# A change to a kernel

A Trainium2 kernel in raw Bass. Each change is traced through the code before it is run; then its result is given, and at the end why.

## The inputs

From the reference program:

~~~python
D_MODEL = 1024
BATCH = 1
SEQ = 256
DEPTH = 1
N_HEADS = 16
N_KV_GROUPS = 4
HEADS_PER_GROUP = N_HEADS // N_KV_GROUPS
D_QK = 96
D_V = 64
CMP_BLOCK = 32
CMP_STRIDE = 16
CMP_HIDDEN = 256
SLC_BLOCK = 64
SLC_TOPN = 16
SLC_QUERY_BLOCK = 64
WINDOW = 512
WIN_QUERY_BLOCK = 128
ATTN_SCALE = D_QK ** -0.5
FORCE_BONUS = 1e6
N_BUCKETS = 32
MAX_DISTANCE = 128
CONV_CHANNELS = D_MODEL
CONV_WIDTH = 31
PEER_HEADS = 8
PEER_NKEYS = 128
PEER_EXPERTS = PEER_NKEYS * PEER_NKEYS
PEER_DQ = 256
PEER_TOPK = 16
PEER_TOKEN_BLOCK = 128
Q_COLS = N_HEADS * D_QK
K_COLS = N_KV_GROUPS * D_QK
V_COLS = N_KV_GROUPS * D_V
NSA_GATE_COLS = 3 * N_HEADS
GLU_COLS = 2 * CONV_CHANNELS
MERGE_COLS = 2 * D_MODEL
IN_SPLITS = (Q_COLS, K_COLS, K_COLS, K_COLS, V_COLS, V_COLS, V_COLS, NSA_GATE_COLS, GLU_COLS, MERGE_COLS)
IN_COLS = sum(IN_SPLITS)
NORM_EPS = 1e-6
NEG_INF = -1e30
kernel_name = 'hybrid_nsa_conformer_peer_block'
~~~

The reference program's inputs, by name, type and shape:

~~~text
x: float32 [1, 256, 1024]
c: float32 [1, 1024]
w_ada: float32 [1, 1024, 6144]
b_ada: float32 [1, 6144]
g_pre_mix: float32 [1, 1024]
g_post_mix: float32 [1, 1024]
g_pre_ffn: float32 [1, 1024]
g_post_ffn: float32 [1, 1024]
rel_table: float32 [32, 16]
w_in: float32 [1, 1024, 7600]
cmp_w1k: float32 [1, 3072, 256]
cmp_w2k: float32 [1, 256, 96]
cmp_pos_k: float32 [1, 32, 96]
cmp_w1v: float32 [1, 2048, 256]
cmp_w2v: float32 [1, 256, 64]
cmp_pos_v: float32 [1, 32, 64]
w_attn_out: float32 [1, 1024, 1024]
conv_w: float32 [1, 31, 1, 1024]
conv_b: float32 [1, 1024]
conv_ln_g: float32 [1, 1024]
conv_ln_b: float32 [1, 1024]
w_conv_out: float32 [1, 1024, 1024]
w_out: float32 [1, 1024, 1024]
peer_wq: float32 [1, 1024, 2048]
peer_subkeys: float32 [1, 8, 2, 128, 128]
peer_u: float32 [1, 16384, 1024]
peer_v: float32 [1, 16384, 1024]
~~~

## The kernel

This version passes the check below. Parts that the changes do not touch are left out, as marked.

~~~python
from contextlib import ExitStack
import numpy as np
import concourse.bass as bass
from concourse import mybir
F32 = mybir.dt.float32
I32 = mybir.dt.int32
U32 = mybir.dt.uint32
ALU = mybir.AluOpType
ACT = mybir.ActivationFunctionType
AX = mybir.AxisListType.X
P = 128
D = 1024
DT = D // P
SEQ = 256
TT = SEQ // P
# ... lines 16 to 21 left out
CMP_ST = 16
# ... lines 23 to 33 left out
NK = 128
# ... lines 35 to 40 left out
RING = 8
# ... lines 42 to 51 left out
T_GLU, T_MERGE, T_QUAD, T_VC, T_V, T_CO, T_AO, T_OUT, T_WQ, TILES = 0, 16, 32, 53, 55, 63, 71, 79, 87, 103
# ... lines 53 to 59 left out
STEPS = [(m, (0,)) for m in range(6)]
# ... lines 61 to 72 left out
    order, place, before, seen = list(range(SOON)), [], [], {}
# ... lines 74 to 86 left out
    place, turn, prior, last = [], [], [], {}
# ... lines 88 to 93 left out
        last[s] = n
    return place, turn, prior
SLOT, TURN, PRIOR = tile_places()
def used(n):
    return n + 1 if n < T_WQ else T_WQ + 1 + WQ_ORDER.index(n - T_WQ)
OUT_BANK = (2, 6)
MERGE_BANK = [4, 0, 1, 5] + [4, 5] * 2
MERGE_BANK_BEFORE = [max((q for q in range(n) if MERGE_BANK[q] == MERGE_BANK[n]), default=-1)
# ... lines 102 to 123 left out
def build(nc, a, out):
    ctx = ExitStack()
    with ctx:
# ... lines 127 to 145 left out
        subk = kT_[:, D:D + 2 * PH * NK].rearrange("p (m k) -> p m k", k=NK)
# ... lines 147 to 151 left out
        sig = sb("sig", [P, 2 * DT, SEQ])
        first_ada = [adaw[:, s, :] for s in range(8)] + [sig[:, 4 * s:4 * s + 4, :].rearrange("p a b -> p (a b)") for s in range(4)]
        first_ada += [arena[:, s, :] for s in range(4)]
        h2 = sig[:, 8:16, :].rearrange("p a b -> p (a b)").rearrange("p (t d) -> p t d", t=TT)
        tb = arena[:, 8:12, :].rearrange("p a b -> p (a b)").rearrange("p (h t) -> p h t", h=HEADS)
        sc = sb("sc", [P, 4096])
        scratch = [sc[:, D:2 * D], yf[:, 0:D]]
        sworks = [v[:, 0:256].rearrange("p (m k) -> p m k", k=NK) for v in scratch]
# ... lines 160 to 162 left out
        rows = [sc[:, 2 * D:3 * D], sc[:, 3 * D:4 * D], sig[:, 12:16, :].rearrange("p a b -> p (a b)"),
                V[:, :, :].rearrange("p a b -> p (a b)")]
        query = qT[:, 0:4, :]
        h2T = qT[:, 4:12, :]
        xs = sc[:, 0:2048].rearrange("p (t d) -> p t d", t=TT)
        ohr = sc[0:BUCKETS + 1, 2048:2560]
        cact = sc[:, 3072:4096]
        turn = sc[:, 2560:2816].rearrange("p (t c) -> p t c", t=TT)
        rcols = sc[:, 2816:3072]
        kcA, kcB, vcAB = (sc[:, 1024 * i:1024 * i + 1024] for i in range(3))
        kcBv = sc[:, 1024:3072]
        ssb = sc[:, :].rearrange("p (t m k) -> p t m k", t=TT, k=NK)
        pair = sb("pair", [P, 2 * D])
        S = pair[:, :].rearrange("p (u b t) -> p u b t", u=4, b=2)
# ... lines 177 to 182 stand in the diff
        scaled = [sc[:, 1024:2048], sc[:, 1024:2048]]
        spare = sb("spare", [P, 2 * D])
        PcT = spare[:, 1024:1280].rearrange("p (u t) -> p u t", u=2)
        htok = spare[:, 0:256].rearrange("p (u n) -> p u n", u=2)
        tbc = spare[:, 512:512 + TT * HEADS * NCMP].rearrange("p (t h n) -> p t h n", t=TT, h=HEADS)
        more = sb("more", [P, 5, D])
        w1v = more[:, 0:4, :].rearrange("p a b -> p (a b)").rearrange("p (l n) -> p l n", n=HID)
        rowat = [qk[:, 3 * D:5 * D]]
# ... lines 191 to 193 left out
        rowat += [pair[:, :], spare[:, :], qk[:, 5 * D:7 * D], qk[:, 0:2 * D]]
        tile_at = [ring[:, i, :] for i in range(RING)]
        tile_at += [arena[:, i, :] for i in (8, 9, 10, 11, 4, 5, 6, 7)]
        tile_at += [spare[:, 0:D], spare[:, D:2 * D], V[:, :, :].rearrange("p a b -> p (a b)"),
                    pair[:, 0:D], pair[:, D:2 * D], *(more[:, i, :] for i in range(5)), yf[:, D:2 * D]]
# ... lines 199 to 205 left out
        vec4 = sb("vec4", [P, 4, DT])
# ... lines 207 to 227 left out
        ident = sb("ident", [P, P])
        ones = sb("ones", [P, P])
# ... lines 230 to 234 left out
        std = sb("std", [P, 8])
        rstd = sb("rstd", [P, 8])
# ... lines 237 to 256 left out
        pb = ctx.enter_context(nc.psum_tensor("pb", [P, 8, 512], F32))
        s_x, s_c, s_cols, s_tbl, s_oh, s_small = (sem(n) for n in
                                                  ("x_in", "c_in", "cols_in", "table_in", "onehot_in", "small_in"))
        p_ao = sem("p_ao")
# ... lines 261 to 267 left out
        ring_used, ada_used = sem("ring_used"), sem("ada_used")
        v_sc, v_p, v_pc, a_o = sem("v_sc"), sem("v_p"), sem("v_pc"), sem("a_o")
        g_const, g_rowok, g_chain = sem("g_const"), sem("g_rowok"), sem("g_chain")
        a_c, a_ss, a_std, a_rev = (sem(n) for n in ("a_c", "a_ss", "a_std", "a_rev"))
        a_evac, a_v, a_gk, a_hk, a_kc, a_gv, a_hv, a_vc, a_stdc, a_z = (
            sem(n) for n in ("a_evac", "a_v", "a_gk", "a_hk", "a_kc", "a_gv", "a_hv", "a_vc", "a_stdc", "a_z"))
        p_tk, p_tv, w1v_in = sem("p_tk"), sem("p_tv"), sem("w1v_in")
        a_cexp, a_exp, a_pt, a_pct, a_h2T, a_q, a_wexp = (
            sem(n) for n in ("a_cexp", "a_exp", "a_pt", "a_pct", "a_h2T", "a_q", "a_wexp"))
        a_s = sem("a_s")
        a_turn, a_gl, a_dg = sem("a_turn"), sem("a_gl"), sem("a_dg")
        p_rev, p_xT, p_mean, p_var, p_hk, p_kc, p_hv, p_vc = (
            sem(n) for n in ("p_rev", "p_xT", "p_mean", "p_var", "p_hk", "p_kc",
                             "p_hv", "p_vc"))
        p_cs, p_s, p_t, p_ct, p_o, p_h2T, p_sc, p_out, p_q = (
            sem(n) for n in ("p_cs", "p_s", "p_t", "p_ct", "p_o", "p_h2T",
                             "p_sc", "p_out", "p_q"))
        v_chain, v_xs, v_hT, v_y, v_pos, v_sq, v_yn, v_zb = (
            sem(n) for n in ("v_chain", "v_xs", "v_hT", "v_y", "v_pos", "v_sq", "v_yn", "v_zb"))
        v_cs, v_csub, v_mx, v_m, v_x2, v_h2 = (
            sem(n) for n in ("v_cs", "v_csub", "v_mx", "v_m", "v_x2",
# ... lines 289 to 296 left out
        v_h2T = sem("v_h2T")
# ... lines 298 to 310 left out
        def _(sp):
# ... lines 312 to 325 left out
            def load(n):
                if PRIOR[n] >= 0:
                    sp.wait_ge(ring_used, used(PRIOR[n]))
# ... lines 329 to 332 left out
                if n == T_WQ + WQ_AT - 1:
                    sp.wait_ge(ring_used, T_WQ)
                sp.dma_start(tile_at[SLOT[n]], a["w_stream"][n]).then_inc(ring_in[SLOT[n]], 16)
# ... lines 336 to 354 left out
        def _(g):
# ... lines 356 to 358 left out
            nc.gpsimd.memset(ones[:, :], 1.0 / D).then_inc(g_const, 1)
# ... lines 360 to 399 left out
            for n in range(TT * NE):
# ... lines 401 to 409 left out
                if n in ATTN_FREE:
                    g.wait_ge(ring_used, T_AO + ATTN_FREE[n])
                if n == MERGED_FREE:
                    g.wait_ge(v_m, TT * DT // 2)
                if n == HALF_FREE:
                    g.wait_ge(ring_used, T_OUT + 4)
                if n == OUT_FREE:
                    g.wait_ge(ring_used, T_WQ)
                if n == LATE:
                    g.wait_ge(ring_used, TILES)
# ... lines 420 to 428 left out
        def _(pe):
            mm = nc.tensor.matmul
# ... lines 431 to 448 left out
            def column_tile(bank, tile, src, ready=None, count=lambda k: k + 1):
                w = tile_at[SLOT[tile]]
                pe.wait_ge(ring_in[SLOT[tile]], 16 * TURN[tile])
                for k in range(DT):
                    if ready is not None:
                        pe.wait_ge(ready, count(k))
                    last = mm(pb[:, bank, 0:SEQ], w[:, k * P:(k + 1) * P], src[:, k, :],
                              start=(k == 0), stop=(k == DT - 1))
                last.then_inc(ring_used, 1)
# ... lines 458 to 463 left out
            for k in range(DT):
# ... lines 465 to 471 left out
                last.then_inc(ring_used, 1)
# ... lines 473 to 475 left out
            mm(pb[0:HEADS, 4, :], table[:, :], ohr, start=True, stop=True).then_inc(p_rev, 1)
            projection(13, T_V)
            def token_tile(k, tile, src, banks, width):
                w = ring[:, SLOT[tile], :]
                pe.wait_ge(ring_in[SLOT[tile]], 16 * TURN[tile])
# ... lines 481 to 485 left out
                last.then_inc(ring_used, 1)
            pe.wait_ge(v_vec, 4)
            nc.tensor.transpose(pb[0:4 * DT, 7, 256:256 + P], vec4[:, :, :].rearrange("p v j -> p (v j)"),
                                ident[:, :]).then_inc(p_vec, 1)
            pe.wait_ge(v_ys, 1)
            mm(pb[:, 4, 0:SEQ], ones[:, :], tmp[:, 0:SEQ], start=True, stop=True).then_inc(p_mean, 1)
            pe.wait_ge(a_evac, evacuated(T_V - 3))
            for k in range(DT):
                token_tile(k, T_V + k, hT, (0, 2), VHALF)
                if k == 5:
                    pe.wait_ge(v_sq, 1)
                    mm(pb[:, 4, SEQ:2 * SEQ], ones[:, :], tmp[:, SEQ:2 * SEQ], start=True, stop=True).then_inc(p_var, 1)
# ... lines 498 to 500 left out
            for n in range(3 * CMP_L // 4):
                l = n // 3 * 4 + n % 3
                src = kcA if l < CMP_ST else kcBv
# ... lines 504 to 540 left out
            def cmp_scores_turned(gi):
                pe.wait_ge(a_cqk, gi + 1)
                nc.tensor.transpose(pb[:, 6 + (gi + 1) % 2, P:2 * P], scT, ident[:, :]).then_inc(p_cs, 1)
            def cmp_transposes(gi):
# ... lines 545 to 549 left out
                nc.tensor.transpose(pb[:, 5, 0:P], Scp[:, :, :].rearrange("p h n -> p (h n)"), ident[:, :]).then_inc(p_ct, 1)
            def scores(n):
# ... lines 552 to 554 left out
                mm(pb[:, n % 2, 0:2 * keys], qT[0:DQK, h, tt * P:(tt + 1) * P], kT[0:DQK, g, 1:3, 0:keys],
                   start=True, stop=True).then_inc(p_s, 1)
            def transposes(n):
# ... lines 558 to 563 left out
                for b in range(2):
                    for kb in range(tt + 1):
                        o = (b * (tt + 1) + kb) * P
                        last = nc.tensor.transpose(pb[:, 2 + n % 2, o:o + P], S[:, n % 4, b, kb * P:(kb + 1) * P],
                                                   ident[:, :])
                last.then_inc(p_t, 1)
            def values(gi, piece):
                tt, g = group_of(gi)
                def sides(v, table, final):
                    for odd in range(2):
                        last = mm(pb[odd * DV:(odd + 1) * DV, 6 + gi % 2, 0:2 * P].rearrange("p (a t) -> p a t", t=P), v,
# ... lines 575 to 577 left out
                if piece == 0:
# ... lines 579 to 582 left out
                    for hh in range(REP):
                        mm(pb[hh % 2 * DV:(hh % 2 + 1) * DV, 6 + gi % 2, hh // 2 * P:(hh // 2 + 1) * P], vc4[:, g, hh, :],
                           PcT[:, gi % 2, :], start=(hh < 2), stop=False, skip_group_check=True)
                pe.wait_ge(a_pt, REP * (gi + 1))
                products = [(b, kb) for b in range(2) for kb in range(tt + 1)]
                mine = products[piece:piece + 1] if tt else products[piece - 1:piece] if piece else []
                for b, kb in mine:
                    last = sides(V[:, kb, (b * GROUPS + g) * DV:(b * GROUPS + g + 1) * DV],
# ... lines 591 to 607 stand in the diff
                    if k == 0:
                        pe.wait_ge(ring_in[SLOT[T_CO + j]], 16 * TURN[T_CO + j])
                        pe.wait_ge(v_zb, j)
                    last = mm(pb[:, 4, 0:SEQ], ring[:, SLOT[T_CO + j], k * P:(k + 1) * P], y[:, k, :],
                              start=(k == 0), stop=(k == DT - 1))
                    if k == DT - 1:
                        last.then_inc(ring_used, 1)
            pe.wait_ge(a_hv, 1)
            for g in range(GROUPS):
                for k in range(2):
                    for hh in range(REP):
                        last = mm(pb[hh * 32:hh * 32 + NCMP, 5, 256 + g * DV:256 + (g + 1) * DV],
# ... lines 620 to 622 left out
            for n in range(NU + 2):
# ... lines 624 to 640 left out
                if n == NU:
                    pe.wait_ge(a_o, GROUPS)
                    pe.wait_ge(v_zb, DT)
                    attention_out_half(0, 0)
                    attention_out_half(0, 1)
                if n == NU + 1:
                    pe.wait_ge(v_mx, 2 * NU)
                    attention_out_half(0, 2)
            pe.wait_ge(a_pct, GROUPS * TT)
            attention_out_half(0, 3)
            for piece in range(REP):
                values(GROUPS * TT - 1, piece)
            for j in range(4, DT):
                attention_out_half(0, j)
            def out_part(t, k, hfs=(0, 1)):
                tile = T_OUT + k
                if 0 in hfs:
                    pe.wait_ge(v_m, (t * DT + k) // 2 + 1)
                    if t == 0:
                        pe.wait_ge(ring_in[SLOT[tile]], 16 * TURN[tile])
                for hf in hfs:
# ... lines 662 to 673 stand in the diff
                t, i = divmod(c, CPT)
                for e in range(CH):
                    n = c * CH + e
                    pe.wait_ge(row_in[PLACE[n]], landed(n))
                    pe.wait_ge(a_dg, n + 1)
                    for hf in range(2):
                        last = mm(pb[:, 4 + 2 * t + hf, :], diag[:, c % DEEP, e, :],
                                  rowat[PLACE[n]][:, D + hf * 512:D + (hf + 1) * 512],
                                  start=(i == 0 and e == 0), stop=False, skip_group_check=True)
                    last.then_inc(p_row_used, 1)
            def subkey_scores(i):
                m, ts = STEPS[i]
                pe.wait_ge(a_q, i + 1)
                if i >= 2:
                    pe.wait_ge(a_s, i - 1)
                for t in ts:
                    last = mm(pb[:, 2 + i % 2, t * NK:(t + 1) * NK], query[:, i % 4, t * P:(t + 1) * P],
                              subk[:, m, :], start=True, stop=True)
                last.then_inc(p_sc, 1)
            def query_columns(i):
                m, ts = STEPS[i]
                if i >= 2:
                    pe.wait_ge(a_q, i - 1)
                if len(ts) == TT:
# ... lines 698 to 710 stand in the diff
                for k in range(DT):
# ... lines 712 to 726 stand in the diff
            query_columns(2)
            query_columns(3)
            subkey_scores(2)
            subkey_scores(3)
            for k in range(4, DT):
                out_part(1, k).then_inc(ring_used, 1)
            expert_chunk(0)
            query_columns(4)
            expert_chunk(1)
# ... lines 736 to 743 stand in the diff
                if c == 2:
                    subkey_scores(6)
                    query_columns(7)
                if c + 5 < len(STEPS):
# ... lines 748 to 751 left out
        def _(act):
# ... lines 753 to 760 left out
            fn(cact, pb[:, 0:2, :].rearrange("p a b -> p (a b)"), ACT.Copy, scale=float(D)).then_inc(a_c, 1)
            act.wait_ge(a_ss, TT)
            fn(std[:, 0:TT], ss[:, 0:TT], ACT.Sqrt, scale=1.0 / D, bias=eps[:, :]).then_inc(a_std, 1)
            for b in range(4):
                if b == 2:
                    act.wait_ge(p_xT, 4)
                    fn(rcols, pb[:, 2, 0:SEQ], ACT.Copy).then_inc(a_xh, 1)
                act.wait_ge(p_xT, b + 2 + b // 2)
                fn(y[:, 2 * b:2 * b + 2, :], pb[:, 4 + b, :].rearrange("p (a t) -> p a t", a=2),
                   ACT.Copy).then_inc(a_xh, 1)
            for k in range(DT):
                act.wait_ge(v_hT, k + 1)
                fn(hT[:, k, :], hT[:, k, :], ACT.Identity, bias=shift[:, k:k + 1]).then_inc(a_hT, 1)
            def evac(n, dst, func):
                act.wait_ge(ring_used, max(n + 1, ROUND))
                fn(dst, pb[:, n if n < ROUND else n % 4, 0:SEQ], func).then_inc(a_evac, 1)
            for n in range(T_MERGE):
                j = n // 2
                if n % 2 == 0:
                    evac(n, upad[:, j, PADT:PADT + SEQ], ACT.Copy)
                else:
                    evac(n, y[:, j, :], ACT.Sigmoid)
                if n == 13:
                    act.wait_ge(p_rev, 1)
                    fn(revsb, pb[0:HEADS, 4, :], ACT.Copy, scale=1.0 / SCALE).then_inc(a_rev, 1)
# ... lines 786 to 791 left out
            for n in range(T_QUAD, T_VC):
                quad, i = divmod(n - T_QUAD, 3)
                act.wait_ge(ring_used, n + 1)
                fn(head_columns(quad, i)[0:DQK, :], pb[0:DQK, n % 4, 0:SEQ], ACT.Copy).then_inc(a_evac, 1)
                fn(head_columns(quad, 3)[i * BLK:(i + 1) * BLK, :], pb[DQK:P, n % 4, 0:SEQ], ACT.Copy).then_inc(a_evac, 1)
            for n in range(T_VC, T_V):
                act.wait_ge(ring_used, n + 1)
                for hf in range(2):
                    for to in range(2):
                        fn(vcT[to * DV:(to + 1) * DV, 2 * (n - T_VC) + hf, :], pb[hf * DV:(hf + 1) * DV, n % 4, 0:SEQ],
                           ACT.Copy).then_inc(a_evac, 1)
            act.wait_ge(p_vec, 1)
            fn(vrow[:, :], pb[0:4 * DT, 7, 256:256 + P], ACT.Copy).then_inc(a_vec, 1)
            for half, src in enumerate((kcA, kcB)):
                act.wait_ge(v_pos, half + 1)
                for i in range(3):
                    fn(src[DQK:P, i::4], src[i * BLK:(i + 1) * BLK, 3::4], ACT.Copy).then_inc(a_pack, 1)
            act.wait_ge(p_var, 1)
            fn(stdc[:, :], pb[:, 4, SEQ:2 * SEQ], ACT.Sqrt, bias=eps[:, :]).then_inc(a_stdc, 1)
            act.wait_ge(ring_used, T_CO)
            for t in range(TT):
                fn(V[:, t, 0:VHALF], pb[:, 2 * t, 0:VHALF], ACT.Copy).then_inc(a_v, 1)
                fn(V[:, t, VHALF:512], pb[:, 2 * t + 1, 0:512 - VHALF], ACT.Copy).then_inc(a_v, 1)
            act.wait_ge(v_yn, 1)
            for j in range(DT):
                fn(y[:, j, :], y[:, j, :], ACT.Silu, scale=cols[:, C_LG + j:C_LG + j + 1],
                   bias=cols[:, C_LB + j:C_LB + j + 1]).then_inc(a_z, 1)
# ... lines 819 to 825 left out
            fn(hidk[:, :, 0:NCG], pb[:, 6, 0:P].rearrange("p (a b) -> p a b", a=2)[:, :, 0:NCG],
               ACT.Copy).then_inc(a_hk, 1)
            act.wait_ge(p_tv, 1)
            fn(hidv[:, :, :], pb[:, 5, 0:P].rearrange("p (a b) -> p a b", a=2), ACT.Copy).then_inc(a_hv, 1)
            act.wait_ge(p_kc, 1)
            act.wait_ge(g_rowok, 5)
            fn(kcT[:, 0:NCG], pb[0:DQK, 6, 256:256 + NCG], ACT.Copy).then_inc(a_kc, 1)
            def cmp_scores_out(gi):
                act.wait_ge(p_cqk, gi + 1)
                act.wait_ge(p_cs, gi)
                fn(scT, pb[:, 6 + (gi + 1) % 2, 0:P], ACT.Copy).then_inc(a_cqk, 1)
            cmp_scores_out(0)
            act.wait_ge(p_vc, 1)
            for hh in range(REP):
                fn(vc4[hh * 32:hh * 32 + NCMP, :, hh, :],
                   pb[hh * 32:hh * 32 + NCMP, 5, 256:256 + GROUPS * DV].rearrange("p (g d) -> p g d", g=GROUPS),
                   ACT.Copy).then_inc(a_vc, 1)
            def exps(n):
                tt, h, g, hh, keys = unit_keys(n)
                for b in range(2):
                    act.wait_ge(v_mx, 2 * n + b + 1)
                    fn(S[:, n % 4, b, 0:keys], S[:, n % 4, b, 0:keys], ACT.Exp, scale=-1.0, bias=nm[:, n % 2, b:b + 1],
                       accum_out=Z[:, n % 2, b:b + 1]).then_inc(a_exp, 1)
            def probabilities_out(n):
# ... lines 850 to 854 left out
                fn(PT[:, gi % 2, 0:2 * (tt + 1), hh * P:(hh + 1) * P],
                   pb[:, 2 + n % 2, 0:2 * P * (tt + 1)].rearrange("p (k t) -> p k t", t=P), ACT.Copy).then_inc(a_pt, 1)
            def attention_out(gi):
                tt, g = group_of(gi)
                act.wait_ge(p_o, gi + 1)
                fn(hT[:, 2 * g:2 * g + 2, tt * P:(tt + 1) * P],
                   pb[:, 6 + gi % 2, 0:2 * P].rearrange("p (a t) -> p a t", t=P), ACT.Copy).then_inc(a_o, 1)
            for n in range(NU + 2):
                gi = n // REP
                if n < NU:
                    exps(n)
                    if n % REP == 0:
                        act.wait_ge(v_csub, gi + 1)
                        fn(Sc[:, :, :], Sc[:, :, :], ACT.Exp, scale=SCALE).then_inc(a_cexp, 1)
# ... lines 869 to 872 left out
                if n < NU and n % REP == 3:
                    act.wait_ge(p_ct, gi + 1)
                    if gi >= 2:
                        act.wait_ge(p_o, gi - 1)
                    fn(PcT[:, gi % 2, :], pb[:, 5, 0:P], ACT.Copy).then_inc(a_pct, 1)
                if n >= 2 * REP + 2 and n % REP == 2:
# ... lines 879 to 884 stand in the diff
                act.wait_ge(a_ss, i)
                fn(std[:, col:col + 1], parts[:, 2 * n - 1:2 * n], ACT.Sqrt, scale=1.0 / D, bias=bias[:, n - 1:n]
                   ).then_inc(a_std, 1)
            def first_norms():
                for hf, done in enumerate((a_half, a_ss)):
                    act.wait_ge(p_out, hf + 1)
                    fn(junk[:, hf * 512:(hf + 1) * 512], pb[:, OUT_BANK[0] + hf, :], ACT.Square,
                       accum_out=parts[:, hf:hf + 1]).then_inc(done, 1)
                root(1, TT + 1, 2)
                for hf, done in enumerate((a_half, a_ss)):
                    act.wait_ge(v_x2, hf + 1)
# ... lines 896 to 901 stand in the diff
                   accum_out=ss[:, 2 + t:3 + t]).then_inc(a_ss, 1)
                act.wait_ge(a_ss, TT + 2 * t + 1)
                fn(std[:, 2 + t:3 + t], ss[:, 2 + t:3 + t], ACT.Sqrt, scale=1.0 / D, bias=eps[:, :]).then_inc(a_std, 1)
            def ffn_norm(t):
                act.wait_ge(v_x2, t + 2)
                fn(squares[t], x[:, t, :], ACT.Square, accum_out=ss[:, 4 + t:5 + t]).then_inc(a_ss, 1)
# ... lines 908 to 920 stand in the diff
                act.wait_ge(v_wsub, k + 1)
                fn(wgt[:, SEG * k:SEG * (k + 1), :], wgt[:, SEG * k:SEG * (k + 1), :], ACT.Exp).then_inc(a_wexp, 1)
            def gelu_next():
                fn(turned[:, :], eps[:, :], ACT.Gelu_apprx_tanh).then_inc(a_turn, 1)
            def coefficients(c):
# ... lines 926 to 928 left out
                for f, (lo, hi) in enumerate(shares_of(c)):
                    act.wait_ge(v_dot, c * CH + hi)
                    fn(gl[:, b, lo:hi], dot[:, b, lo:hi], ACT.Gelu_apprx_tanh).then_inc(a_gl, 1)
                    act.wait_ge(v_cf, shares_done(c) + f + 1)
                    for s in range(lo, hi):
                        fn(diag[:, b, s, :], ident[:, :], ACT.Copy, scale=cf[:, b, s:s + 1]).then_inc(a_dg, 1)
# ... lines 935 to 940 stand in the diff
            def query_out(i):
# ... lines 942 to 956 stand in the diff
            query_out(3)
            score_out(2)
            score_out(3)
            coefficients(0)
# ... lines 961 to 994 left out
        def _(dve):
# ... lines 996 to 1008 left out
            dve.wait_ge(a_std, 1)
            ch.link(V_.reciprocal(rstd[:, 0:TT], std[:, 0:TT]))
            dve.wait_ge(g_const, 4)
            for t in range(TT):
                V_.tensor_scalar(turn[:, t, :], ident[:, :], rstd[:, t:t + 1], float(D), ALU.mult, ALU.mult).then_inc(v_xs, 1)
# ... lines 1014 to 1060 left out
            V_.tensor_tensor(vec4[:, 0, :], mod[:, 16:24], cols[:, C_GOM:C_GOM + DT], ALU.mult).then_inc(v_vec, 1)
            V_.scalar_tensor_tensor(out=vec4[:, 1, :], in0=mod[:, 32:40], scalar=1.0,
                                    in1=cols[:, C_GPF:C_GPF + DT], op0=ALU.add, op1=ALU.mult).then_inc(v_vec, 1)
            V_.tensor_copy(vec4[:, 2, :], mod[:, 24:32]).then_inc(v_vec, 1)
            V_.tensor_tensor(vec4[:, 3, :], mod[:, 40:48], cols[:, C_GOF:C_GOF + DT], ALU.mult).then_inc(v_vec, 1)
# ... lines 1066 to 1083 left out
            V_.tensor_tensor(blocks(vcAB[0:DV, :]), blocks(vcf[0:DV, :]),
                             posv[0:DV, :].unsqueeze(1).broadcast_to((DV, n, CMP_ST)), ALU.add).then_inc(v_pos, 1)
            V_.tensor_tensor(blocks(vcAB[DV:P, 0:(n - 1) * CMP_ST]), blocks(vcf[DV:P, CMP_ST:]),
                             posv[DV:P, :].unsqueeze(1).broadcast_to((DV, n - 1, CMP_ST)), ALU.add).then_inc(v_pos, 1)
# ... lines 1088 to 1094 left out
            def conv_merged(j):
                dve.wait_ge(ring_used, T_CO + j + 1)
# ... lines 1097 to 1133 left out
            def gated(n, ready):
                tt, h, g, hh, keys = unit_keys(n)
                dve.wait_ge(v_chain, ready)
# ... lines 1137 to 1161 left out
            def merged(q):
                t, js = q // (DT // 2), slice(2 * (q % (DT // 2)), 2 * (q % (DT // 2)) + 2)
                if t:
                    dve.wait_ge(ring_used, T_AO + js.stop)
                else:
                    dve.wait_ge(p_ao, js.stop)
                ts = slice(t * P, (t + 1) * P)
                m = stdc[:, :].rearrange("p (j t) -> p j t", j=2)
                ch.link(V_.tensor_tensor(m, pb[:, MERGE_BANK[q], 0:2 * P].rearrange("p (j t) -> p j t", j=2),
                                         sig[:, js, ts], ALU.mult))
                V_.tensor_tensor(y[:, js, ts], m, upad[:, js, ts], ALU.add).then_inc(v_m, 1)
                dve.wait_ge(v_m, q + 1)
            for q in range(DT // 2):
                merged(q)
            def root_bias(n):
                dve.wait_ge(a_half, n)
                V_.tensor_scalar(bias[:, n - 1:n], parts[:, 2 * n - 2:2 * n - 1], 1.0 / D, EPS, ALU.mult, ALU.add
                                 ).then_inc(v_bias, 1)
            def first_norms():
                root_bias(1)
                cs = [slice(hf * 512, (hf + 1) * 512) for hf in range(2)]
                for hf in range(2):
                    if hf:
                        dve.wait_ge(a_ss, TT + 1)
                    V_.tensor_tensor(scaled[0][:, cs[hf]], pb[:, OUT_BANK[0] + hf, :], rows[0][:, cs[hf]], ALU.mult
                                     ).then_inc(v_sc, 1)
                dve.wait_ge(v_sc, 2)
                dve.wait_ge(a_std, 2)
                ch.link(V_.reciprocal(rstd[:, 2:3], std[:, 2:3]))
# ... lines 1191 to 1208 stand in the diff
            def token_norms(t):
                dve.wait_ge(a_ss, TT + 2 * t + 1)
                V_.tensor_tensor(scaled[t], pb[:, OUT_BANK[t]:OUT_BANK[t] + 2, :].rearrange("p a b -> p (a b)"), rows[0],
                                 ALU.mult).then_inc(v_sc, 1)
                dve.wait_ge(v_sc, 2 * t + 1)
                dve.wait_ge(a_std, 2 * t + 2)
                ch.link(V_.reciprocal(rstd[:, 2 + t:3 + t], std[:, 2 + t:3 + t]))
                V_.scalar_tensor_tensor(out=x[:, t, :], in0=scaled[t], scalar=rstd[:, 2 + t:3 + t], in1=x[:, t, :],
                                        op0=ALU.mult, op1=ALU.add).then_inc(v_x2, 1)
                dve.wait_ge(v_x2, t + 2)
                V_.tensor_tensor(scaled[t], x[:, t, :], rows[1], ALU.mult).then_inc(v_sc, 1)
                dve.wait_ge(v_sc, 2 * t + 2)
                dve.wait_ge(a_std, 2 * t + 3)
                ch.link(V_.reciprocal(rstd[:, 4 + t:5 + t], std[:, 4 + t:5 + t]))
                V_.scalar_tensor_tensor(out=h2[:, t, :], in0=scaled[t], scalar=rstd[:, 4 + t:5 + t], in1=rows[2],
                                        op0=ALU.mult, op1=ALU.add).then_inc(v_h2, 1)
# ... lines 1225 to 1231 stand in the diff
                dve.wait_ge(v_chain, n)
                for m in range(n_rows):
                    ch.add(V_.max_index(idxs(m)[:, 0:8], vals(m)[:, 0:8], src(m)))
                    n = ch.add(V_.match_replace(work(m), vals(m)[:, 0:8], src(m), -3.0e38))
# ... lines 1236 to 1242 left out
            def retrieve(k, part):
# ... lines 1244 to 1246 left out
                if part == 0:
                    dve.wait_ge(a_s, max(SCORED[t][2 * HU * q:2 * HU * (q + 1)]))
                    top16(2 * HU, lambda m: ssb[:, t, 2 * HU * q + m, :], lambda m: swork[:, m, :],
                          lambda m: v16[:, m, :], lambda m: i16[:, m, :])
                if part == 1:
                    ch.add(V_.tensor_copy(i16f[:, :, :], i16[:, :, :]))
                    for h in range(HU):
                        n = ch.add(V_.tensor_tensor(cand[:, h, :].rearrange("p (a b) -> p a b", a=TOPK),
                                                    pair[:, h, 0, :].unsqueeze(2).broadcast_to((P, TOPK, TOPK)),
                                                    pair[:, h, 1, :].unsqueeze(1).broadcast_to((P, TOPK, TOPK)), ALU.add))
# ... lines 1257 to 1259 left out
                if part == 2:
# ... lines 1261 to 1263 left out
                    ch.link(V_.tensor_tensor(oneh, iota16[:, :].unsqueeze(1).unsqueeze(1).broadcast_to((P, 2, TOPK, TOPK)),
                                             paf[:, :, :].unsqueeze(3).broadcast_to((P, 2, TOPK, TOPK)), ALU.is_equal))
                    ch.link(V_.tensor_tensor(oneh, oneh, i16f[:, :, :].unsqueeze(2).broadcast_to((P, 2, TOPK, TOPK)),
# ... lines 1267 to 1283 left out
            def expert_dots(c, between=lambda s: None):
# ... lines 1285 to 1287 left out
                for f, (lo, hi) in enumerate(shares_of(c)):
                    for s in range(lo, hi):
# ... lines 1290 to 1294 left out
                        V_.tensor_tensor_reduce(out=u, in0=u, in1=h2[:, c // CPT, :], scale=1.0,
# ... lines 1296 to 1302 left out
            def decode(lo, shift, mask, one, n, width):
# ... lines 1304 to 1307 left out
                ch.link(V_.tensor_tensor(one, iota16[:, 0:width].unsqueeze(1).unsqueeze(1).broadcast_to((P, 2, n, width)),
                                         paf[:, :, ps].unsqueeze(3).broadcast_to((P, 2, n, width)), ALU.is_equal))
                ch.link(V_.tensor_tensor(one, one, i16f[:, :, 0:width].unsqueeze(2).broadcast_to((P, 2, n, width)),
                                         ALU.mult))
                ch.link(V_.tensor_reduce(e12[:, :, ps], one, AX, ALU.add))
                V_.scalar_tensor_tensor(out=idx[:, 0:SEG, :].rearrange("p a b -> p (a b)")[:, ps],
                                        in0=e12[:, 0, ps], scalar=float(NK), in1=e12[:, 1, ps],
                                        op0=ALU.mult, op1=ALU.add).then_inc(v_idx if lo == 8 else v_first, 1)
            def first_unit():
                dve.wait_ge(a_s, max(SCORED[0][0:2 * HU]))
                for m in range(2):
                    n = ch.add(V_.max(v16[:, m, 0:8], ssb[:, 0, m, :]))
                dve.wait_ge(v_chain, n)
                n = ch.add(V_.tensor_tensor(sub, v16[:, 0, 0:8].unsqueeze(2).broadcast_to((P, 8, 8)),
                                            v16[:, 1, 0:8].unsqueeze(1).broadcast_to((P, 8, 8)), ALU.add))
                for m in range(2):
                    k = ch.add(V_.max_index(i16[:, m, 0:8], v16[:, m, 0:8], ssb[:, 0, m, :]))
                dve.wait_ge(v_chain, k)
                ch.link(V_.tensor_copy(i16f[:, :, 0:8], i16[:, :, 0:8]))
                V_.scalar_tensor_tensor(out=idx[:, 0, 0:1], in0=i16f[:, 0, 0:1], scalar=float(NK), in1=i16f[:, 1, 0:1],
                                        op0=ALU.mult, op1=ALU.add).then_inc(v_first, 1)
                ch.link(V_.tensor_copy(block8[:, :].rearrange("p (a b) -> p a b", a=8), sub))
                ch.link(V_.max(t16[:, 0, 0:8], block8[:, :]))
# ... lines 1331 to 1336 stand in the diff
                for m in range(2):
                    k = ch.add(V_.match_replace(sworks[0][:, m, :], v16[:, m, 0:8], ssb[:, 0, m, :], -3.0e38))
                dve.wait_ge(v_chain, k)
                for m in range(2):
# ... lines 1341 to 1345 left out
                ch.link(V_.tensor_tensor(whole, v16[:, 0, :].unsqueeze(2).broadcast_to((P, TOPK, TOPK)),
                                        v16[:, 1, :].unsqueeze(1).broadcast_to((P, TOPK, TOPK)), ALU.add))
# ... lines 1348 to 1352 left out
                V_.tensor_tensor(weights(0), t16[:, :, :], t16[:, :, 0:1].broadcast_to((P, HU, TOPK)),
# ... lines 1354 to 1357 left out
            def finish_tile(t):
                dve.wait_ge(rows_in, 64)
                dve.wait_ge(p_row_used, NE * (t + 1))
                V_.tensor_tensor(scaled[1][:, 512:D], pb[:, 5 + 2 * t, :], rows[3][:, 512:D], ALU.mult).then_inc(v_hi, 1)
                root_bias(3 + t)
                ch.link(V_.tensor_tensor(scaled[1][:, 0:512], pb[:, 4 + 2 * t, :], rows[3][:, 0:512], ALU.mult))
                dve.wait_ge(v_hi, t + 1)
                dve.wait_ge(a_std, 6 + t)
                ch.link(V_.reciprocal(rstd[:, 6 + t:7 + t], std[:, 6 + t:7 + t]))
                for hf in range(2):
                    cs = slice(hf * 512, (hf + 1) * 512)
                    V_.scalar_tensor_tensor(out=x[:, t, cs], in0=scaled[1][:, cs], scalar=rstd[:, 6 + t:7 + t],
# ... lines 1370 to 1404 left out
def kernel(**inputs):
# ... lines 1406 to 1411 left out
    q, kc, ks, kw, vc, vs, vw, gn, glu, gm = (w_in[:, at[i]:at[i + 1]] for i in range(10))
# ... lines 1413 to 1460 left out
~~~

## The check

Each version is built for the chip and then run in the instruction-level simulator with its race detector on. The run must end, and the outputs must be finite and agree with the reference within bounds. A version can fail by a data race, a semaphore race, a deadlock, NaN or inf, wrong values, a read of memory that it has not written, or a refusal by the build. The simulator fills memory that was never written with NaN and refuses most reads of bytes that still belong to an earlier tile.

## Change 1, to the kernel above

~~~diff
--- before.py
+++ after.py
@@ -177,6 +177,7 @@
         revsb = pair[0:HEADS, 0:512]
         crow = pair[0:1, 0:D]
         junk = sc[:, 0:1024]
+        stdd = sc[:, 512:512 + P]
         tmp = pair[:, D:2 * D]
         squares = [junk, yf[:, 0:D]]
         PT = arena[:, 4:8, :].rearrange("p a b -> p (a b)").rearrange("p (u k t) -> p u k t", u=2, t=512)
@@ -591,17 +592,18 @@
                                  PT[:, gi % 2, b * (tt + 1) + kb, :], (b, kb) == products[-1])
                     if (b, kb) == products[-1]:
                         last.then_inc(p_o, 1)
-            def attention_out_half(t, j):
+            def attention_out_half(t, j, ks=range(DT)):
                 tile = T_AO + j
                 if t == 0:
                     pe.wait_ge(ring_in[SLOT[tile]], 16 * TURN[tile])
                 q, side = divmod(t * DT + j, 2)
-                if side == 0 and MERGE_BANK_BEFORE[q] >= 0:
+                if side == 0 and MERGE_BANK_BEFORE[q] >= 0 and 0 in ks:
                     pe.wait_ge(v_m, MERGE_BANK_BEFORE[q] + 1)
-                for k in range(DT):
+                for k in ks:
                     last = mm(pb[:, MERGE_BANK[q], side * P:(side + 1) * P], tile_at[SLOT[tile]][:, k * P:(k + 1) * P],
                               hT[:, k, t * P:(t + 1) * P], start=(k == 0), stop=(k == DT - 1))
-                last.then_inc(ring_used if t else p_ao, 1)
+                if DT - 1 in ks:
+                    last.then_inc(ring_used if t else p_ao, 1)
             def conv_pieces(n):
                 j, ks = CO_UNITS[n] if n < len(CO_UNITS) else (DT, ())
                 for k in ks:
@@ -662,12 +664,12 @@
                     last = mm(pb[:, OUT_BANK[t] + hf, :], y[:, k, t * P:(t + 1) * P],
                               tile_at[SLOT[tile]][:, hf * 512:(hf + 1) * 512], start=(k == 0), stop=(k == DT - 1))
                 return last
-            def h2_transposes(t):
+            def turned_into(bank, src, ready, count):
                 for j in range(DT):
                     if j % 4 == 0:
-                        pe.wait_ge(v_h2, 4 if t else 1 + j // 4)
-                    last = nc.tensor.transpose(pb[:, OUT_BANK[t] + j // 4, (j % 4) * P:(j % 4 + 1) * P],
-                                               h2[:, t, j * P:(j + 1) * P], ident[:, :])
+                        pe.wait_ge(ready, count(j // 4))
+                    last = nc.tensor.transpose(pb[:, bank + j // 4, (j % 4) * P:(j % 4 + 1) * P],
+                                               src[:, j * P:(j + 1) * P], ident[:, :])
                     if j % 4 == 3:
                         last.then_inc(p_h2T, 1)
             def expert_chunk(c):
@@ -698,13 +700,16 @@
                     column_tile(i % 2, T_WQ + m, h2T)
                     return
                 pe.wait_ge(ring_in[SLOT[T_WQ + m]], 16 * TURN[T_WQ + m])
+                wide = P + 1 if i < 2 else P
                 for k in range(DT):
-                    if ts[0] and k % 4 == 0:
-                        pe.wait_ge(a_h2T, DT // 2 + k // 4 + 1)
-                    elif ts[0] == 0:
-                        pe.wait_ge(a_h2T if k >= 4 else v_h2T, k % 4 + 1)
-                    last = mm(pb[:, i % 2, 0:P], tile_at[SLOT[T_WQ + m]][:, k * P:(k + 1) * P],
-                              h2T[:, k, ts[0] * P:(ts[0] + 1) * P], start=(k == 0), stop=(k == DT - 1))
+                    if i < 2 and k % 4 == 0:
+                        pe.wait_ge(v_h2T, k // 4 + 1)
+                    elif ts[0] and k % 4 == 0:
+                        pe.wait_ge(a_h2T, 1 + DT + k // 4 + 1)
+                    elif i >= 2 and ts[0] == 0:
+                        pe.wait_ge(a_h2T, 1 + k + 1)
+                    last = mm(pb[:, i % 2, 0:wide], tile_at[SLOT[T_WQ + m]][:, k * P:(k + 1) * P],
+                              h2T[:, k, ts[0] * P:ts[0] * P + wide], start=(k == 0), stop=(k == DT - 1))
                 last.then_inc(ring_used if ts[0] else p_q, 1)
             pe.wait_ge(a_pt, NU)
             for hf in range(2):
@@ -712,15 +717,21 @@
                     last = out_part(0, k, (hf,))
                 last.then_inc(p_out, 1)
             pe.wait_ge(a_o, GROUPS * TT)
-            for j in range(3):
-                attention_out_half(1, j)
-            h2_transposes(0)
+            attention_out_half(1, 0)
+            attention_out_half(1, 1, range(0, 4))
+            turned_into(OUT_BANK[0], x[:, 0, :], v_x2, lambda b: b + 1)
             pe.wait_ge(sub_in, 16)
+            pe.wait_ge(a_h2T, 1)
             query_columns(0)
+            pe.wait_ge(a_z, DT + 1)
+            mm(pb[:, 7, 0:P], ones[:, :], stdd, start=True, stop=True).then_inc(p_rev, 1)
             query_columns(1)
             subkey_scores(0)
             subkey_scores(1)
-            for j in range(3, DT):
+            attention_out_half(1, 1, range(4, DT))
+            pe.wait_ge(a_s, 2)
+            turned_into(OUT_BANK[0], h2[:, 0, :], v_h2, lambda b: b + 1)
+            for j in range(2, DT):
                 attention_out_half(1, j)
             for k in range(4):
                 out_part(1, k).then_inc(ring_used, 1)
@@ -736,8 +747,8 @@
             query_columns(5)
             subkey_scores(4)
             subkey_scores(5)
-            h2_transposes(1)
-            pe.wait_ge(a_h2T, DT // 2 + 2)
+            turned_into(OUT_BANK[1], h2[:, 1, :], v_h2, lambda b: 4)
+            pe.wait_ge(a_h2T, 1 + DT + 2)
             query_columns(6)
             for c in range(2, TT * CPT):
                 expert_chunk(c)
@@ -879,6 +890,7 @@
                     attention_out((n - 2 * REP - 2) // REP)
             for gi in range(GROUPS * TT - 2, GROUPS * TT):
                 attention_out(gi)
+            fn(h2T[:, :, P:P + 1], vec4[:, 2, :].unsqueeze(2), ACT.Copy, scale=float(D)).then_inc(a_h2T, 1)
             fn(turned[:, :], eps[:, :], ACT.Sqrt).then_inc(a_turn, 1)
             def root(n, i, col):
                 act.wait_ge(v_bias, n)
@@ -896,6 +908,8 @@
                     fn(junk[:, hf * 512:(hf + 1) * 512], x[:, 0, hf * 512:(hf + 1) * 512], ACT.Square,
                        accum_out=parts[:, 2 + hf:3 + hf]).then_inc(done, 1)
                 root(2, TT + 2, 4)
+                act.wait_ge(a_std, 3)
+                fn(stdd, ident[:, :], ACT.Copy, scale=std[:, 4:5]).then_inc(a_z, 1)
             def out_norm(t):
                 act.wait_ge(ring_used, T_WQ)
                 fn(squares[t], pb[:, OUT_BANK[t]:OUT_BANK[t] + 2, :].rearrange("p a b -> p (a b)"), ACT.Square,
@@ -908,13 +922,14 @@
                 act.wait_ge(a_ss, TT + 2 * t + 2)
                 fn(std[:, 4 + t:5 + t], ss[:, 4 + t:5 + t], ACT.Sqrt, scale=1.0 / D, bias=eps[:, :]).then_inc(a_std, 1)
             def first_h2_out():
-                act.wait_ge(p_h2T, 2)
-                for j in range(DT // 2, DT):
-                    fn(h2T[:, j, 0:P], pb[:, OUT_BANK[0] + 1, (j % 4) * P:(j % 4 + 1) * P], ACT.Identity,
+                act.wait_ge(p_q, 2)
+                for j in range(DT):
+                    act.wait_ge(p_h2T, 3 + j // 4)
+                    fn(h2T[:, j, 0:P], pb[:, OUT_BANK[0] + j // 4, (j % 4) * P:(j % 4 + 1) * P], ACT.Identity,
                        scale=vec4[:, 1, j:j + 1], bias=vec4[:, 2, j:j + 1]).then_inc(a_h2T, 1)
             def h2_out(t):
                 for b in range(2):
-                    act.wait_ge(p_h2T, 2 * t + b + 1)
+                    act.wait_ge(p_h2T, 2 * t + 2 + b + 1)
                     fn(h2T[:, 4 * b:4 * b + 4, t * P:(t + 1) * P], pb[:, OUT_BANK[t] + b, :].rearrange("p (a t) -> p a t", a=4),
                        ACT.Copy).then_inc(a_h2T, 1)
             def unit_exp(k):
@@ -935,6 +950,9 @@
             def score_out(i):
                 m, ts = STEPS[i]
                 act.wait_ge(p_sc, i + 1)
+                if i < 2:
+                    fn(ssb[:, 0, m, :], pb[:, 2 + i, 0:NK], ACT.Copy, scale=rstd[:, 4:5]).then_inc(a_s, 1)
+                    return
                 fn(ssb[:, ts[0]:ts[-1] + 1, m, :],
                    pb[:, 2 + i % 2, ts[0] * NK:(ts[-1] + 1) * NK].rearrange("p (t k) -> p t k", k=NK),
                    ACT.Copy).then_inc(a_s, 1)
@@ -942,15 +960,18 @@
                 m, ts = STEPS[i]
                 if ts == (0,):
                     act.wait_ge(p_q, i + 1)
+                    if i < 2:
+                        fn(query[:, i, 0:P + 1], pb[:, i, 0:P + 1], ACT.Copy).then_inc(a_hv, 1)
+                        return
                 else:
                     act.wait_ge(ring_used, used(T_WQ + m))
                 fn(query[:, i % 4, ts[0] * P:(ts[-1] + 1) * P], pb[:, i % 2, 0:len(ts) * P], ACT.Copy).then_inc(a_q, 1)
             first_norms()
-            first_h2_out()
             query_out(0)
             query_out(1)
             score_out(0)
             score_out(1)
+            first_h2_out()
             unit_exp(0)
             gelu_next()
             query_out(2)
@@ -1191,18 +1212,26 @@
                 for hf in range(2):
                     V_.scalar_tensor_tensor(out=x[:, 0, cs[hf]], in0=scaled[0][:, cs[hf]], scalar=rstd[:, 2:3],
                                             in1=x[:, 0, cs[hf]], op0=ALU.mult, op1=ALU.add).then_inc(v_x2, 1)
-                root_bias(2)
+                for b in range(2):
+                    dve.wait_ge(p_h2T, b + 1)
+                    V_.tensor_tensor(h2T[:, 4 * b:4 * b + 4, 0:P], pb[:, OUT_BANK[0] + b, :].rearrange("p (j t) -> p j t", j=4),
+                                     vec4[:, 1, 4 * b:4 * b + 4].unsqueeze(2).broadcast_to((P, 4, P)), ALU.mult
+                                     ).then_inc(v_h2T, 1)
+                    if b == 0:
+                        root_bias(2)
                 dve.wait_ge(v_x2, 2)
                 dve.wait_ge(a_std, 3)
                 ch.link(V_.reciprocal(rstd[:, 4:5], std[:, 4:5]))
                 for hf in range(2):
                     V_.tensor_scalar(h2[:, 0, cs[hf]], x[:, 0, cs[hf]], rstd[:, 4:5], None, ALU.mult).then_inc(v_h2, 1)
-                dve.wait_ge(p_h2T, 1)
-                for j in range(DT // 2):
-                    V_.tensor_scalar(h2T[:, j, 0:P], pb[:, OUT_BANK[0], j * P:(j + 1) * P],
-                                     vec4[:, 1, j:j + 1], vec4[:, 2, j:j + 1], ALU.mult, ALU.add).then_inc(v_h2T, 1)
+                dve.wait_ge(p_rev, 2)
+                for i in range(2):
+                    dve.wait_ge(a_hv, i + 2)
+                    V_.scalar_tensor_tensor(out=query[:, i, 0:P], in0=pb[:, 7, 0:P], scalar=query[:, i, P:P + 1],
+                                            in1=query[:, i, 0:P], op0=ALU.mult, op1=ALU.add).then_inc(a_q, 1)
             def first_h2():
                 dve.wait_ge(v_h2, 2)
+                dve.wait_ge(p_h2T, 4)
                 ch.link(V_.tensor_tensor(h2[:, 0, :], h2[:, 0, :], rows[1], ALU.mult))
                 V_.tensor_tensor(h2[:, 0, :], h2[:, 0, :], rows[2], ALU.add).then_inc(v_h2, 1)
                 dve.wait_ge(v_h2, 3)
@@ -1225,7 +1254,6 @@
                 dve.wait_ge(v_h2, t + 3)
             dve.wait_ge(rows_in, 48)
             first_norms()
-            merged(DT // 2)
             def top16(n_rows, src, work, vals, idxs):
                 for m in range(n_rows):
                     n = ch.add(V_.max(vals(m)[:, 0:8], src(m)))
@@ -1331,6 +1359,7 @@
                 ch.link(V_.max_index(p16[:, 0:8], t16[:, 0, 0:8], block8[:, :]))
                 decode(1, 3, 7, eights[:, :, 0:7], 7, 8)
                 dve.wait_ge(v_first, 2)
+                merged(DT // 2)
                 merged(DT // 2 + 1)
                 first_h2()
                 n = ch.add(V_.match_replace(block8[:, :], t16[:, 0, 0:8], block8[:, :], -3.0e38))
~~~

### Trace

1. The diff in order.
 - `stdd = sc[:, 512:640]` is a new name inside `junk`.
 - `attention_out_half` gains `ks`.
 - `turned_into` replaces `h2_transposes` (banks, source and semaphore become parameters).
 - `query_columns` gets `wide` of 129 for i<2 and new waits.
 - PE main order: x is turned first, queries 0 and 1 come earlier, bank 7 gets a std broadcast, then h2 is turned.
 - The t=1 turn waits for 1+DT+2.
 - ACT writes column P of `h2T`, and writes `stdd` (`a_z`).
 - `first_h2_out` and `h2_out` use new counts.
 - `score_out` scales by `rstd`; `query_out` increments `a_hv`.
 - ACT call order changes.
 - DVE `first_norms` makes `h2T` and finishes queries 0 and 1 (`a_q`); `first_h2` waits for `p_h2T`.
 - `merged(4)` moves.

2. Is the algebra the same? The old query is W^T(gain·x·rstd + shift). The new one gives W^T(gain·x) in columns 0..127 and W^T(D·shift) in column 128. `ones` holds 1/D and `stdd` is diag(std), so bank 7 is std[t]/D on every partition. The DVE adds (std/D)·(D·Wshift), and `score_out` multiplies by `rstd[:, 4:5]`, with token t on partitions. The result is the old score up to rounding. For i≥2, `first_h2_out` rebuilds the full `h2T`.

3. `stdd` against `junk`. The second-half Square writes `junk[:, 512:1024]` and raises `a_ss`; `root(2, TT+2, 4)` waits for `a_ss` 4 before the Sqrt, and `act.wait_ge(a_std, 3)` follows. Values of `a_std`: initial 1, root 1 gives 2, root 2 gives 3. So `std` col 4 and the bytes are settled. Does `ssb` overwrite it? `ssb[:,0,m]` is sc[128m:128m+128], so `stdd` is m=4. Scores 0 and 1 land in sc[0:256]; score 4 follows PE work issued after the bank 7 matmul. Closed.

4. Column P of `h2T` (qT heads 4..11). ACT writes it after `attention_out(7)`, which waits for `p_o` 8; the score matmuls reading `qT` precede that, and the Trainium skill says matmuls complete in program order. Its source `vec4[:, 2, :]` is DVE-written, ordered through `v_vec`, `p_vec`. PE waits for `a_h2T` 1 before query 0. `h2_out(1)` overwrites it only after `p_h2T` 5, far behind queries 0 and 1. Shapes are [P,8,1] both sides.

5. First turn, banks 2 and 3. They held out_part(0). `v_x2` 1 comes after `v_sc` 2, so the DVE has read both halves, and its second half waited for `a_ss` TT+1, so ACT has too. j=0..3 read x columns 0..511 under `v_x2` 1, j=4..7 under 2. `p_h2T` becomes 1, 2. The DVE writes `h2T[:, 0:4, 0:P]`, then 4:8, raising `v_h2T` to 1, 2; query k=0 waits 1, k=4 waits 2.

6. Banks of queries 0 and 1: 0 and 1, last held by merges q=1 and q=2. Those merges run on the DVE ahead of `first_norms`, so `v_x2` covers them. 129 fp32 columns stay in one bank. Bank 7 last held values(7); PE waited for `a_o` 8. PE writes bank 7 again in out_part(1), after `a_q` 2, hence after both DVE reads.

7. Does shared use of `a_q` make a semaphore race? The DVE supplies 1 and 2; ACT's first increment is `query_out(2)`, needing `p_q` 3, which PE issues after both `subkey_scores` waited for `a_q` 1 and 2. So the order is fixed. `a_hv`: 1 from hidv, 2 and 3 from query_out; DVE waits `i + 2` are 2, 3. `p_rev`: 1 early, 2 now. `a_z`: 8 Silus, then 9 = DT+1. All agree.

8. `rstd[:, 4:5]` on ACT: written through `ch.link` before the DVE's `a_q` increments, then PE, then `p_sc`. Ordered. The DVE's stt has one PSUM input, one SBUF input and a [P,1] scalar, which is legal.

9. Second turn. `a_s` 2 frees banks 2 and 3 from score reads. Sources need `v_h2` 1, 2. `p_h2T` becomes 3, 4. `first_h2_out` waits for `p_q` 2, so queries 0 and 1 have read the old `h2T`, then for `3 + j // 4`. Its eight increments take `a_h2T` to 2..9; query 2 waits for `1 + k + 1`, 2..9. subkey_scores(2) rewrites bank 2 after those waits, so ACT has read it. `first_h2` changes h2 only after `p_h2T` 4. Third turn: 5 and 6, matching `2*1+2+b+1`; `a_h2T` 10 and 11 match the waits.

10. Split accumulation: (1,1) is q=4 side 1, bank 4, columns 128..255, k 0..3 then 4..7. Between them PE writes banks 0, 1, 2, 3 and 7 only, so bank 4's bits stand; side 0 was complete before. `ring_used` rises only with k=7.

11. Does moving `merged(4)` deadlock? PE at j=2 (q=5, bank 5) waits for `v_m` 4, already met. j=4 (q=6, bank 4) waits for `v_m` 5. `merged(4)` needs `ring_used` T_AO+2, reached at j=1, and the DVE reaches it after `a_s` from scores 0 and 1, which precede. j=6 needs `merged(5)`, which needs T_AO+4, reached at j=3. ACT gives `stdd` before `query_out(0)`, so the `a_z` wait closes. No cycle.

12. Query 0 now runs with one t=1 attention tile released instead of three. Would loads of T_WQ tiles or `sub_in` need `ring_used` beyond T_AO+1? `tile_at` has 8+8+11 = 27 places; 8 AO, 8 OUT and 2 WQ tiles make 18. The placement lines and the `sub_in` issue are left out, so this stays open, without a printed fault.

13. Weighing: every count, bank and byte traced closes. The riskiest new access is the `first_h2_out` rewrite of `h2T`, closed by `act.wait_ge(p_q, 2)`. The residual risks are hidden load order and rounding in expert choice. The forecast is a pass.

Verdict before the run: it passes the check (chance of passing: 80 in 100).

### Result

The version passed the check. It also gave the right result on a Trainium2 chip.

## Why change 1 passed

A near version failed with a data race:

~~~text
RaceCondition: Single-core race (core 0)
READ(sig) without proper synchronization with prior op WRITE(sig) which is DVE instruction #739, but this READ is only synchronized with DVE instructions through #737.
Prior Instruction I-8329 : DVE TensorTensor wait:S[v_chain]>=367 out=[dt.float32@sig_set+2048:[[4096, 128], [1, 1024]]] in=[dt.float32@sig_set+2048:[[4096, 128], [1, 1024]], dt.float32@sig_set+3072:[[4096, 128], [1, 1024]]] op=AluOpType.add  update:S[v_h2]++1
[cut]
~~~

From that version to this one:

~~~diff
--- before.py
+++ after.py
@@ -730,8 +730,8 @@
             subkey_scores(1)
             attention_out_half(1, 1, range(4, DT))
+            pe.wait_ge(a_s, 2)
+            turned_into(OUT_BANK[0], h2[:, 0, :], v_h2, lambda b: b + 1)
             for j in range(2, DT):
                 attention_out_half(1, j)
-            pe.wait_ge(a_s, 2)
-            turned_into(OUT_BANK[0], h2[:, 0, :], v_h2, lambda b: b + 1)
             for k in range(4):
                 out_part(1, k).then_inc(ring_used, 1)
@@ -1232,4 +1232,5 @@
             def first_h2():
                 dve.wait_ge(v_h2, 2)
+                dve.wait_ge(p_h2T, 4)
                 ch.link(V_.tensor_tensor(h2[:, 0, :], h2[:, 0, :], rows[1], ALU.mult))
                 V_.tensor_tensor(h2[:, 0, :], h2[:, 0, :], rows[2], ALU.add).then_inc(v_h2, 1)
~~~

The easiest place to break is `h2[:, 0, :]`. The second `turned_into` reads it on PE, and `first_h2` then multiplies and adds into the same bytes on DVE. `dve.wait_ge(p_h2T, 4)` keeps it right. The first turn raises `p_h2T` to 1 and 2 and the second to 3 and 4, so 4 means that all eight transposes of `h2` are done.

The near version lacked that wait and put the turn after the `attention_out_half(1, j)` loop. Its message names the unordered write: a DVE add into `sig` that takes `sig_set+2048` and `sig_set+3072` and raises `v_h2`. That is `first_h2`'s add of `rows[2]`. The READ is unnamed, likely the PE transposes. "Only through #737" fits j=6's wait for `v_m` 6, since `merged(DT // 2 + 1)` stands just ahead of `first_h2`.

The new position helps too. `merged(5)` waits for `ring_used` T_AO+4, which j=3 raises. That matmul now follows the transposes, and the Trainium skill's TensorE page says matmuls complete in program order. By the code, either differing line would order the pair; neither alone was run. The rule comes from the message and the code: an in-place rewrite on one engine needs an ordering with another engine's read.

The trace in hindsight. The forecast was right. Step 9 decided it: "`first_h2` changes h2 only after `p_h2T` 4" is the ordering that the near version lacked. Step 13 named the `h2T` rewrite as riskiest; the run shown concerns `h2`.

Step 1 is false at "The t=1 turn waits for 1+DT+2". That turn waits for `v_h2` 4; the wait for `a_h2T` 11 stands after it and gates `query_columns(6)`.

The other counts recompute: `p_h2T` 1 to 6, `a_h2T` 1, 2..9, 10 and 11, `a_hv` 2 and 3, `a_z` 9, `v_m` 4, 5 and 6. Step 12 rested on left-out placement lines. The pass settles its doubt about load order, and step 13's doubt about rounding for this check's inputs.

To carry over. When a change makes PE transpose a buffer that DVE later rewrites in place, look for a DVE wait, direct or through a later PE matmul's increment, that covers the last transpose before the rewrite.
